# A change to a kernel

A Trainium2 kernel in raw Bass. Each change is traced through the code before it is run; then its result is given, and at the end why.

## The inputs

From the reference program:

~~~python
D_MODEL = 1024
BATCH = 1
SEQ = 512
DEPTH = 2
DEC_BATCH = 8
DEC_SEQ = 4
PAST_LEN = 4096
PAGE_SIZE = 128
N_A_LAYERS = DEPTH // 2
N_B_LAYERS = DEPTH - N_A_LAYERS
CONV_WIDTH = 31
D_FF = 4 * D_MODEL
N_HEADS = 8
QK_NOPE_DIM = 128
QK_ROPE_DIM = 64
V_HEAD_DIM = 128
Q_LORA = 768
KV_LORA = 256
ROPE_BASE = 10000.0
Q_BLOCK = 128
RMS_EPS = 1e-6
LN_EPS = 1e-5
ATTN_SCALE = (QK_NOPE_DIM + QK_ROPE_DIM) ** -0.5
kernel_name = 'yoco_conformer_conv_mla_decoder_step'
_drawn_inputs = setup_inputs
def setup_inputs(seed: int = 0) -> dict:
    key = jax.random.key(seed)
    ks = iter(jax.random.split(key, 40))
    f32 = jnp.float32
    n_pages = PAST_LEN // PAGE_SIZE
    n_used = DEC_BATCH * n_pages
    n_phys = (n_used * 5) // 4
    def nrm(shape, scale):
        return jax.random.normal(next(ks), shape, f32) * scale
    def gain(shape):
        return 1.0 + nrm(shape, 0.05)
    na, nbl = N_A_LAYERS, N_B_LAYERS
    d = D_MODEL
    page_table = jax.random.permutation(next(ks), n_phys)[:n_used].reshape(DEC_BATCH, n_pages).astype(jnp.int32)
    return {
        'x_prompt': nrm((BATCH, SEQ, d), 1.0),
        'x_sample': nrm((DEC_BATCH, DEC_SEQ, d), 1.0),
        'state_conv': nrm((na, DEC_BATCH, CONV_WIDTH - 1, d), 0.5),
        'cache_ckv': nrm((n_phys, PAGE_SIZE, KV_LORA), 1.0),
        'cache_kpe': nrm((n_phys, PAGE_SIZE, QK_ROPE_DIM), 1.0),
        'page_table': page_table,
        'g_mix': gain((DEPTH, d)),
        'g_ffn': gain((DEPTH, d)),
        'w_up': nrm((DEPTH, d, D_FF), d ** -0.5),
        'w_down': nrm((DEPTH, D_FF, d), 0.5 * D_FF ** -0.5),
        'w_pw1': nrm((na, d, 2 * d), d ** -0.5),
        'b_pw1': nrm((na, 2 * d), 0.02),
        'w_dw': nrm((na, CONV_WIDTH, d), CONV_WIDTH ** -0.5),
        'b_dw': nrm((na, d), 0.02),
        'g_cln': gain((na, d)),
        'b_cln': nrm((na, d), 0.02),
        'w_pw2': nrm((na, d, d), d ** -0.5),
        'b_pw2': nrm((na, d), 0.02),
        'g_kv_in': gain((d,)),
        'w_dkv': nrm((d, KV_LORA), d ** -0.5),
        'g_ckv': gain((KV_LORA,)),
        'w_kr': nrm((d, QK_ROPE_DIM), d ** -0.5),
        'w_uk': nrm((KV_LORA, N_HEADS, QK_NOPE_DIM), KV_LORA ** -0.5),
        'w_uv': nrm((KV_LORA, N_HEADS, V_HEAD_DIM), KV_LORA ** -0.5),
        'w_dq': nrm((nbl, d, Q_LORA), d ** -0.5),
        'g_q': gain((nbl, Q_LORA)),
        'w_uq': nrm((nbl, Q_LORA, N_HEADS * QK_NOPE_DIM), Q_LORA ** -0.5),
        'w_qr': nrm((nbl, Q_LORA, N_HEADS * QK_ROPE_DIM), Q_LORA ** -0.5),
        'w_o': nrm((nbl, N_HEADS * V_HEAD_DIM, d), (N_HEADS * V_HEAD_DIM) ** -0.5),
        'g_final': gain((d,)),
    }
def setup_inputs(seed=0):
    import zlib
    import numpy as np
    out = dict(_drawn_inputs(seed))
    spreads = {}
    factors = {'cache_ckv': 2.77,
     'cache_kpe': 5.254,
     'b_pw1': 2.716,
     'b_cln': 4.382,
     'b_pw2': 2.711,
     'g_q': 8.0}
    for name, (base, spread) in spreads.items():
        noise = np.random.default_rng([zlib.crc32(name.encode()), seed]).standard_normal(out[name].shape)
        drawn = base * np.exp(spread * noise) if base else spread * noise
        out[name] = __import__('jax').numpy.asarray(drawn.astype(out[name].dtype))
    for name, factor in factors.items():
        out[name] = (out[name] * factor).astype(out[name].dtype)
    return out
~~~

## The kernel

This version passes the check below. Parts that the changes do not touch are left out, as marked.

~~~python
from contextlib import ExitStack
import concourse.bass as bass
import numpy as np
from concourse import mybir
F32 = mybir.dt.float32
F32R = mybir.dt.float32r
I32 = mybir.dt.int32
ALU = mybir.AluOpType
ACT = mybir.ActivationFunctionType
AX = mybir.AxisListType
P = 128
D = 1024
DC = D // P
NP = 512
NB, NT = 8, 4
NS = NB * NT
T = NP + NS
HALF = T // 2
# ... lines 19 to 29 left out
NH = 8
ROPE = 64
QL, KL = 768, 256
QC, KC = QL // P, KL // P
# ... lines 34 to 37 left out
CPS = PAST // CK
NCH = NB * CPS
CB = 6
SETS = 4
SK = CK // 2
NSC = NCH // 2
SPB = CPS // 2
# ... lines 45 to 50 left out
VEC, at = {}, 0
# ... lines 52 to 57 left out
CON, at = {}, 0
# ... lines 59 to 62 left out
class Seq:
    def __init__(self, eng, sem, lag=0, n=0):
        self.eng, self.sem, self.n, self.lag, self.term = eng, sem, n - lag, 0, None
    def __call__(self, k=1):
        self.n += k
        if self.term is not None:
            self.eng.wait_ge(self.sem, self.term + self.n)
        elif self.n > 0:
            self.eng.wait_ge(self.sem, self.n)
# ... lines 72 to 76 left out
class Unit:
    def __init__(self, kind, n, nk, block=None, col=0, c=0, m=P):
        self.kind, self.n, self.nk, self.block, self.col, self.c, self.m = kind, n, nk, block, col, c, m
def plan():
    units, blocks = [], []
    def block(name, n, k, cols, dmas=1):
        blocks.append(dict(name=name, n=n, k=k, cols=cols, dmas=dmas, last=None))
# ... lines 84 to 92 left out
    for c in range(DC):
        b = block("pw1", c, DC, 2 * P, 2)
        units.extend([Unit("a", c, DC, b, 0), Unit("g", c, DC, b, P)])
# ... lines 96 to 98 left out
    units.append(Unit("kr", 0, DC, block("kr", 0, DC, P, 2), 0))
    pairs("dq", QC)
    uq = [None]
    def queries(h):
        if h % 2 == 0:
# ... lines 104 to 118 stand in the diff
        if x.block is not None:
            blocks[x.block]["last"] = u
    need = [0, 0]
    for n, b in enumerate(blocks):
        need[n % 2] += 16 * b["dmas"]
        b["landed"] = need[n % 2]
    return units, blocks
def decoder_program(nc, xT, hist, vecs, cons, rope_tab, rows0, page_table, cache_ckv, cache_kpe, w_pw1, w_pw2, w_up, w_down,
                    w_dkv, w_kr, w_dq, w_uq, w_qr, w_uk, w_ukT, w_uv, w_o,
                    o_y, o_convp, o_convs, o_ckv, o_kpe):
    units, blocks = plan()
    NU = len(units)
    at_u = {}
    for u, un in enumerate(units):
        at_u.setdefault((un.kind, un.n, un.c), u)
    U_PW2, U_KV, U_KR, U_DQ = at_u["pw2", 0, 0], at_u["dkv", 0, 0], at_u["kr", 0, 0], at_u["dq", 0, 0]
    U_WO = at_u["wo", 0, 0]
# ... lines 136 to 139 left out
    with ExitStack() as ctx:
        def sb(name, shape, dt=F32, to=ctx):
            return to.enter_context(nc.sbuf_tensor(name, shape, dt))
        def sem(name):
            return ctx.enter_context(nc.semaphore(name))
        x = sb("x", [P, DC, T])
        mh, ml = sb("mh", [P, DC, T], F32R), sb("ml", [P, DC, T], F32R)
        raw = sb("raw", [P, 2, DC * 2 * P])
        wh, wl = sb("wh", [P, 2, D], F32R), sb("wl", [P, 2, D], F32R)
        t0, t1 = sb("t0", [P, T]), sb("t1", [P, T])
        sq = sb("sq", [P, 2, T])
        acc = sb("acc", [P, T])
        rstd = sb("rstd", [P, T])
        vec, con = sb("vec", [P, NVEC]), sb("con", [P, NCON])
        qs = sb("qs", [P, KC + 2, NB, NS])
# ... lines 155 to 160 left out
        ps = ctx.enter_context(nc.psum_tensor("ps", [P, 8, 512], F32))
        first_half = ExitStack()
        xh, xl = sb("xh", [P, DC, T], F32R, first_half), sb("xl", [P, DC, T], F32R, first_half)
# ... lines 164 to 169 left out
        mean, acc2 = sb("mean", [P, T], F32, conv_mem), sb("acc2", [P, T], F32, conv_mem)
        invd = sb("invd", [P, P], F32, conv_mem)
        sm, var, rs = sb("sm", [P, 5, 2], F32, conv_mem), sb("var", [P, 5], F32, conv_mem), sb("rs", [P, 5], F32, conv_mem)
        tap = sb("tap", [P, NB, NT, TAPS], F32, conv_mem)
        conv_mem.close()
        att_mem = ExitStack()
        wukT, wuk = sb("wukT", [P, NH, KL], F32, att_mem), sb("wuk", [P, KC, NH, P], F32, att_mem)
# ... lines 177 to 183 stand in the diff
        kv_mem = ExitStack()
        kv, rk = sb("kv", [P, 3, T], F32, kv_mem), sb("rk", [P, T], F32, kv_mem)
        kv_mem.close()
        pth, ptl = sb("pth", [P, 10 * P], F32R, att_mem), sb("ptl", [P, 10 * P], F32R, att_mem)
        att_mem.close()
# ... lines 189 to 207 left out
        kt = sb("kt", [P, 10, SK], F32, smp_mem)
# ... lines 209 to 216 left out
        s_vec, s_con, s_hist, s_idx, s_att = (sem(n) for n in ("s_vec", "s_con", "s_hist", "s_idx", "s_att"))
        s_x = [sem(f"s_x{i}") for i in range(4)]
        w_in = [sem("w_in0"), sem("w_in1")]
        w_hi, w_lo = sem("w_hi"), sem("w_lo")
        mm, freed = sem("mm"), sem("freed")
        src, hi, lo = sem("src"), sem("hi"), sem("lo")
        sq_src, sq_out, sq_used = sem("sq_src"), sem("sq_out"), sem("sq_used")
        sum_mm, root, recip = sem("sum_mm"), sem("root"), sem("recip")
        setup = sem("setup")
        dve_at, act_at, pool_at = sem("dve_at"), sem("act_at"), sem("pool_at")
        gate_in, gate = sem("gate_in"), sem("gate")
        u_out = sem("u_out")
        diag_out, conv_mm, conv_used = sem("diag_out"), sem("conv_mm"), sem("conv_used")
        part_act, part_dve, fold_mm = sem("part_act"), sem("part_dve"), sem("fold_mm")
        half_sum, half_mm, mean_out = sem("half_sum"), sem("half_mm"), sem("mean_out")
# ... lines 232 to 238 stand in the diff
        pt_mm, pt_hi, pt_lo = sem("pt_mm"), sem("pt_hi"), sem("pt_lo")
        pv_mm, pv_hi, pv_lo = sem("pv_mm"), sem("pv_hi"), sem("pv_lo")
        qn_out, qa_mm = sem("qn_out"), sem("qa_mm")
        c_in = [sem(f"c_in{i}") for i in range(CB)]
        kt_mm, kt_act, kt_dve = sem("kt_mm"), sem("kt_act"), sem("kt_dve")
        ks_mm, ks_max, ks_exp = sem("ks_mm"), sem("ks_max"), sem("ks_exp")
        kp_mm, kp_out = sem("kp_mm"), sem("kp_out")
        ko_mm, ko_out = sem("ko_mm"), sem("ko_out")
        n_mm, n_max, n_exp, n_pt, n_out = (sem(n) for n in ("n_mm", "n_max", "n_exp", "n_pt", "n_out"))
        zeros = sem("zeros")
        e_in, e_diff, e_exp, e_wn, e_fold, e_mm, e_out = (
            sem(n) for n in ("e_in", "e_diff", "e_exp", "e_wn", "e_fold", "e_mm", "e_out"))
        s_mm, s_hi, s_lo = sem("s_mm"), sem("s_hi"), sem("s_lo")
        y_out, y_out2, s_out = sem("y_out"), sem("y_out2"), sem("s_out")
        ident = con[:, CON["ident"]:CON["ident"] + P]
        ones = con[:, CON["ones"]:CON["ones"] + P]
        cos, sin = rope[:, 0, :], rope[:, 1, :]
# ... lines 256 to 266 left out
        def halves(ap):
            return ap.rearrange("p (a b) -> p a b", a=2)
        def acc_of(u):
            return ps[:, 2 * (u % 2):2 * (u % 2) + 2, 0:HALF]
        def f32(ap):
            return ap.bitcast(F32)
# ... lines 273 to 278 left out
        def keys_at(n):
            return ps[:, RING[n % 4], :]
# ... lines 281 to 288 left out
        qns = acc[:, 0:NH * NS].rearrange("p (h s) -> p h s", s=NS)
        def weight(w, u):
            un = units[u]
            return w[:, u % 2, 0:un.nk * un.m].rearrange("p (c m) -> p c m", c=un.nk)
        def weight_raw(u):
            un = units[u]
            if un.kind == "uk":
                return wuk[:, :, un.n, :]
            if un.kind == "uv":
                return wuv[:, :, 2 * un.n:2 * un.n + 2, :].rearrange("p c h m -> p c (h m)")
            b = blocks[un.block]
            place = raw[:, un.block % 2, 0:b["k"] * b["cols"]].rearrange("p (c m) -> p c m", c=b["k"])
            return place[:, :, un.col:un.col + P]
        NORMS = [DC, DC, DC, DC, KC, QC, DC, DC]
# ... lines 303 to 309 stand in the diff
            def place_of(n):
                b = blocks[n]
                return raw[:, n % 2, 0:b["k"] * b["cols"]].rearrange("p (c m) -> p c m", c=b["k"])
# ... lines 313 to 380 left out
        def _(pool):
# ... lines 382 to 426 left out
            def gather(j):
                if j >= CB:
                    pool.wait_ge(ko_mm, 1 + (j - CB) // 2 + 1)
                at = rows[:, j // CPS, j % CPS:j % CPS + 1]
# ... lines 431 to 460 left out
            for c in range(DC - YP, DC):
                pf.tensor_tensor(yo[:, c, :], yo[:, c, :], rstd[:, :], ALU.mult).then_inc(y_out2, 1)
        @block.scalar
        def _(act):
            af = nc.scalar
# ... lines 466 to 468 left out
            def load_roots():
                af.activation(eps[:, 2:3], eps[:, 0:1], ACT.Sqrt).then_inc(act_at, 1)
                own()
            def high(u, landed=None, over=None):
# ... lines 473 to 477 left out
                if u >= 2:
                    act.wait_ge(mm, u - 1 if over is None else over)
                af.activation(weight(wh, u), weight_raw(u), ACT.Copy).then_inc(w_hi, 1)
            def ahead(u):
                if u + 2 < NU:
                    high(u + 2)
            def split_hi(dst, a, scale=1.0):
                af.activation(dst, a, ACT.Copy, scale=scale).then_inc(hi, 1)
            nsq = [0]
            def square(a):
                lo_sq()
                af.activation(sq[:, nsq[0] % 2, :], a, ACT.Square).then_inc(sq_out, 1)
                nsq[0] += 1
            def root_of(dim, e=0, to=None):
# ... lines 492 to 500 stand in the diff
                    square(v[:, k, :])
            def partial(c):
                act.wait_ge(conv_mm, c + 1)
                if c > 0:
                    act.wait_ge(fold_mm, c)
                for i in range(2):
                    af.activation(vst[:, i, :], ps[:, conv_bank(c) + i, :], ACT.Copy).then_inc(part_act, 1)
# ... lines 508 to 521 left out
            for c in range(DC):
# ... lines 523 to 526 left out
                af.activation(t1[:, :], t1[:, :], ACT.Sigmoid, bias=V("b_pw1", DC + c)).then_inc(gate, 1)
# ... lines 528 to 544 left out
            def new_x(u, dst, g):
                ahead(u)
                c = units[u].n
                act.wait_ge(freed, u + 1)
# ... lines 549 to 571 left out
            act.wait_ge(mm, U_KV)
            for c in range(KC):
                ahead(U_KV + c)
                for k in range(c * DC // KC, (c + 1) * DC // KC):
                    split_hi(mh[:, k, :], x[:, k, :], V("g_mix1", k))
            for c in range(KC):
                act.wait_ge(freed, U_KV + c + 1)
                square(kv[:, c, :])
            def low_rank(c):
                ahead(U_DQ + c)
                act.wait_ge(freed, U_DQ + c + 1)
                split_hi(xh[:, c, :], t0[:, :], V("g_q", c))
# ... lines 584 to 590 stand in the diff
            src_(3)
            for c in range(KC):
                split_hi(kh[:, c, :], kv[:, c, 0:NP])
            for part in (slice(0, 64), slice(64, P)):
                at = slice(0, 2) if part.start == 0 else slice(2, 4)
                split_hi(kr[part, at, :], kv[part, KC, 0:NP].unsqueeze(1).to_broadcast([64, 2, NP]))
            af.activation(k_new[:, :, :], kv[:, :, NP:T], ACT.Copy).then_inc(kcopy, 1)
            for c in range(2, QC):
# ... lines 599 to 609 stand in the diff
                for e in range(2):
                    for half in range(2):
                        af.activation(
                            qs[64 * half:64 * half + 64, KC + half, :, NT * (2 * n + e):NT * (2 * n + e + 1)],
# ... lines 614 to 633 stand in the diff
                    p = pr[:, POFF[i]:POFF[i] + P * (i + 1)]
# ... lines 635 to 641 stand in the diff
            rotary(0)
            rotary_samples(0)
            project(0)
            for h in range(NH):
                softmax()
                if h + 1 < NH:
                    if (h + 1) % 2 == 0:
                        rotary((h + 1) // 2)
# ... lines 650 to 676 stand in the diff
            def folded_out(b):
# ... lines 678 to 684 stand in the diff
                              accum_out=stn[:, n, 1:2]).then_inc(n_exp, 1)
            keys(0, (4, 6))
            act.wait_ge(n_pt, 1)
            af.activation(pn[:, :, :].rearrange("p a b -> p (a b)"), ps[0:NS, 5, 0:2 * P], ACT.Copy).then_inc(n_out, 1)
            keys(0, (8,))
            for i in range(NSC):
# ... lines 691 to 698 left out
                af.activation(pts[:, :, :].rearrange("p a b -> p (a b)"), ps[:, 5, :], ACT.Copy).then_inc(kp_out, 1)
# ... lines 700 to 705 left out
            af.activation(mh[:, :, NP:T], ps[:, 5, 0:NH * NS].rearrange("p (h s) -> p h s", s=NS), ACT.Copy).then_inc(s_hi, 1)
# ... lines 707 to 710 left out
            for c in range(DC):
                u = LASTF[1] + DC + c
                ahead(u)
                act.wait_ge(freed, u + 1)
                square(x[:, c, :])
                af.activation(yo[:, c, :], x[:, c, :], ACT.Copy, scale=V("g_final", c)).then_inc(y_in, 1)
            root_of(D)
        @block.vector
        def _(dve):
# ... lines 720 to 722 left out
            def link(ins):
                ins.then_inc(dve_at, 1)
                own()
# ... lines 726 to 748 left out
            def scaled(u, dst):
                dve.wait_ge(mm, u + 1)
                df.tensor_tensor(halves(dst), acc_of(u), halves(rstd[:, :]), ALU.mult).then_inc(freed, 1)
                dve.wait_ge(freed, u + 1)
# ... lines 753 to 923 left out
            nrot = [0]
            def turn(dst):
                nrot[0] += 4
                dve.wait_ge(s_att, 64)
                dve.wait_ge(rot, nrot[0])
                df.tensor_tensor(t1[:, :], t1[:, :], sin, ALU.mult).then_inc(dve_at, 1)
                df.tensor_tensor(t0[:, :], t0[:, :], cos, ALU.mult).then_inc(dve_at, 1)
                own(2)
                df.tensor_tensor(dst, t0[:, :], t1[:, :], ALU.add).then_inc(src, 1)
# ... lines 933 to 940 left out
            dve.wait_ge(src, FB * DC + 1)
            low_rank(0)
            reciprocal(rk[:, :])
            for c in range(KC):
                df.scalar_tensor_tensor(kv[:, c, :], kv[:, c, :], V("g_ckv", c), rk[:, :], ALU.mult, ALU.mult).then_inc(src, 1)
# ... lines 946 to 948 left out
            for c in range(KC):
                low(kl[:, c, :], kv[:, c, 0:NP], kh[:, c, :])
            hi_(2)
            nlo[0] += 2
            df.tensor_tensor(kr[0:64, 2, :], kv[0:64, KC, 0:NP], f32(kr[0:64, 0, :]), ALU.subtract).then_inc(lo, 1)
            df.tensor_tensor(kr[64:P, 1, :], kv[64:P, KC, 0:NP], f32(kr[64:P, 2, :]), ALU.subtract).then_inc(lo, 1)
            for c in range(2, QC):
                low_rank(c)
                add_square(False)
# ... lines 958 to 965 stand in the diff
                df.tensor_tensor(xl[0:64, QC, 0:NP], t0[64:P, 0:NP], f32(xl[64:P, QC, 0:NP]), ALU.subtract).then_inc(lo, 1)
            def project(h):
                if h > 0:
                    low_done()
                    dve.wait_ge(qn_out, h)
                scaled(PROJ[h], tq)
                low(xl[:, QC + 1, :], tq, xh[:, QC + 1, :])
                df.tensor_copy(qns[:, h, :], tq[:, NP:T]).then_inc(qn_out, 1)
            khi_, vhi_ = Seq(dve, k_hi), Seq(dve, v_hi)
# ... lines 975 to 988 stand in the diff
                for i in (3, 2, 1, 0):
                    sc_()
                    df.tensor_tensor_reduce(out=prob(i), in0=ps[:, SBANK[i], 0:P * (i + 1)], in1=mask_prompt(i), scale=-SCALE, scalar=BIG,
                                            op0=ALU.add, op1=ALU.min, accum_out=stat[:, 0, i:i + 1]).then_inc(sc_max, 1)
            def normed():
                exp_(4)
                link(df.reciprocal(stat[:, 2, :], stat[:, 1, :]))
# ... lines 996 to 1003 stand in the diff
                softmax()
                normed()
                if h + 1 < NH:
# ... lines 1007 to 1009 left out
                for g in range(3):
                    pth_()
                    df.tensor_tensor(ptl[:, TGROUPS[g]], ps[:, 4 + g, 0:TGROUPS[g].stop - TGROUPS[g].start], f32(pth[:, TGROUPS[g]]),
# ... lines 1013 to 1028 stand in the diff
                dve.wait_ge(zeros, 5)
                at, g = SPB * (b % 2), NS * (b % SETS)
                for s in range(SETS):
                    df.tensor_copy(e_g[:, s, :, :], st[NS * s:NS * (s + 1), at:at + SPB, :]).then_inc(e_in, 1)
                df.tensor_copy(e_g[:, SETS, 0, :], stn[g:g + NS, b // SETS, :]).then_inc(e_in, 1)
            def folds(b):
# ... lines 1035 to 1037 left out
                for s in range(SETS):
                    df.tensor_tensor(fold_w[NS * s:NS * (s + 1), b % 2, :, :], ident32.unsqueeze(1).to_broadcast([NS, SPB, NS]),
                                     wn[:, s, :].unsqueeze(2).to_broadcast([NS, SPB, NS]), ALU.mult).then_inc(e_fold, 1)
                g = b % SETS
                df.tensor_scalar(fold_new[NS * g:NS * (g + 1), g, :], ident32, wn[:, SETS, 0:1], None, ALU.mult).then_inc(e_fold, 1)
            def weights(b):
                dve.wait_ge(e_in, (SETS + 1) * (b + 1))
                link(df.tensor_reduce(e_m[:, 0:1], e_g[:, :, :, 0], AX.XY, ALU.max))
                df.tensor_scalar(e_d[:, :, :], e_g[:, :, :, 0], e_m[:, 0:1], None, ALU.subtract).then_inc(e_diff, 1)
                dve.wait_ge(e_exp, b + 1)
                link(df.tensor_tensor(e_t[:, :, :], e_w[:, :, :], e_g[:, :, :, 1], ALU.mult))
                link(df.tensor_reduce(e_m[:, 1:2], e_t[:, :, :], AX.XY, ALU.add))
                link(df.reciprocal(e_m[:, 2:3], e_m[:, 1:2]))
                if b > 0:
                    dve.wait_ge(e_fold, (SETS + 1) * b)
                df.tensor_scalar(wn[:, :, :], e_w[:, :, :], e_m[:, 2:3], None, ALU.mult).then_inc(e_wn, 1)
            def values_out(i):
                dve.wait_ge(ko_mm, i + 2)
# ... lines 1056 to 1067 stand in the diff
                    df.tensor_copy(onew[:, :, :].rearrange("p a b -> p (a b)"), ps[:, 6, :]).then_inc(ko_out, 1)
                else:
                    values_out(i - 1)
                if i >= SPB and i % SPB == 0:
# ... lines 1072 to 1074 left out
                m = st[:, i % SETS, 0:1]
                link(df.tensor_reduce(m, ps[:, 3 + i % 2, :], AX.X, ALU.max))
                df.tensor_scalar(nmx[:, i % SETS:i % SETS + 1], m, -SCALE, None, ALU.mult).then_inc(ks_max, 1)
# ... lines 1078 to 1086 stand in the diff
                new_x(U_WO + c, xl2, xh2, "g_ffn1")
            reciprocal()
            mlp(1)
            for c in range(DC):
                u = LASTF[1] + DC + c
                dve.wait_ge(mm, u + 1)
                df.tensor_tensor(halves(x[:, c, :]), acc_of(u), halves(x[:, c, :]), ALU.add).then_inc(freed, 1)
# ... lines 1094 to 1097 left out
            for c in range(DC - YP):
                df.tensor_tensor(yo[:, c, :], yo[:, c, :], rstd[:, :], ALU.mult).then_inc(y_out, 1)
        @block.tensor
        def _(pe):
            tf = nc.tensor
            lo_, root_ = Seq(pe, lo), Seq(pe, root, 1)
            nsum = [0]
            def begin(u, split=None, free=None):
                pe.wait_ge(w_lo, u + 1 if split is None else split)
                if u >= 2:
                    pe.wait_ge(freed, u - 1 if free is None else free)
            def product(u, ah, al, fresh=False, split=None, free=None, cols=None):
                begin(u, split, free)
                hw, lw = weight(wh, u), weight(wl, u)
                nk = units[u].nk
                cols = cols or [(h, slice(h * HALF, (h + 1) * HALF), HALF) for h in range(2)]
                for k in range(nk):
                    if fresh:
                        lo_()
                    for n, (w, a) in enumerate(((hw, ah), (hw, al), (lw, ah))):
                        for bank, part, width in cols:
                            m = tf.matmul(ps[:, 2 * (u % 2) + bank, 0:width], w[:, k, :], a[:, k, part],
                                          start=(k == 0 and n == 0), stop=(k == nk - 1 and n == 2))
                m.then_inc(mm, 1)
            def sums():
                nsum[0] += 1
                pe.wait_ge(sq_used, sum(NORMS[:nsum[0]]))
                root_()
                for h in range(2):
                    m = tf.matmul(ps[:, 6 + h, 0:HALF], ones, acc[:, h * HALF:(h + 1) * HALF], start=True, stop=True)
                m.then_inc(sum_mm, 1)
# ... lines 1129 to 1208 left out
            for j in range(5):
                at = slice(0, P) if j < 4 else slice(P - NS, P)
# ... lines 1211 to 1234 left out
            sums()
            product(U_KV + 1, xh, xl)
            product(U_KR, xh, xl)
            lo_(DC)
            product(U_DQ, mh, ml)
            sums()
            for c in range(1, QC):
                product(U_DQ + c, mh, ml)
# ... lines 1243 to 1254 stand in the diff
                m.then_inc(mm, 1)
            def scores(h):
                lo_(3 if h % 2 == 0 else 1)
                pe.wait_ge(freed, UK[h] + 1)
                e = h % 2
                for i in (3, 2, 1, 0):
                    if i == 0 and h > 0:
                        pe.wait_ge(pv_lo, h)
                    q, n = slice(i * P, (i + 1) * P), P * (i + 1)
                    out = ps[:, SBANK[i], 0:n]
                    tf.matmul(out, xh[:, QC + 1, q], knh[:, 0:n], start=True, stop=False)
                    tf.matmul(out, xh[:, QC + 1, q], knl[:, 0:n], start=False, stop=False)
                    tf.matmul(out, xl[:, QC + 1, q], knh[:, 0:n], start=False, stop=False)
                    qr = (xh, xl)[e][:, QC, q]
                    tf.matmul(out, qr, kr[:, 3 * e, 0:n], start=False, stop=False)
                    tf.matmul(out, qr, kr[:, 2 - e, 0:n], start=False, stop=True).then_inc(sc_mm, 1)
            def turned(h):
                pe.wait_ge(pr_out, 4 * h + 4)
                for j in range(4):
                    for i in range(j, 4):
                        at = (3 * P if j == 3 else 0) + (i - j) * P
                        at = at - P if j == 3 else at
                        m = tf.transpose(ps[:, 4 + min(j, 2), at:at + P],
                                         pr[:, POFF[i] + j * P:POFF[i] + (j + 1) * P], ident)
# ... lines 1279 to 1325 stand in the diff
                for g in groups:
                    j, k = 2 * i + g // 5, g % 5
                    if k == 0:
                        pe.wait_ge(c_in[j % CB], 32 * (j // CB + 1))
                    n = 10 * i + g
                    if n >= 4:
                        pe.wait_ge((kt_act, kt_dve)[n % 2], (n - 4) // 2 + 1)
                    for q in range(4):
                        a = (rotaries(j)[:, 2 * q * ROPE:2 * (q + 1) * ROPE] if k == 4 else
# ... lines 1335 to 1340 stand in the diff
                pe.wait_ge(kt_dve, 5 * (i + 1))
                for c in range(3):
                    for s in range(SETS):
                        q = qs[:, c if c < KC else KC + s % 2, b, :]
                        k = kt[:, 5 * (s // 2) + (2 * (s % 2) + c if c < KC else 4), :]
                        m = tf.matmul(ps[NS * s:NS * (s + 1), 3 + i % 2, :], q, k, start=(c == 0), stop=(c == 2))
# ... lines 1347 to 1374 left out
            def probs_turned(i):
# ... lines 1376 to 1378 left out
                for q in range(SETS):
                    m = tf.transpose(ps[:, 5, q * P:(q + 1) * P], ss[:, q * P:(q + 1) * P], ident)
                m.then_inc(kp_mm, 1)
            def values(i):
                pe.wait_ge(kp_out, i + 1)
                pe.wait_ge(ko_out, i + 1)
                for q in range(SETS):
                    for s in range(SETS):
                        r = 2 * q + s % 2
# ... lines 1388 to 1397 stand in the diff
            for i in range(NSC):
                if i >= SPB and i % SPB == 1:
# ... lines 1400 to 1419 stand in the diff
def kernel(x_prompt, x_sample, state_conv, cache_ckv, cache_kpe, page_table, g_mix, g_ffn, w_up, w_down,
           w_pw1, b_pw1, w_dw, b_dw, g_cln, b_cln, w_pw2, b_pw2, g_kv_in, w_dkv, g_ckv, w_kr, w_uk, w_uv,
           w_dq, g_q, w_uq, w_qr, w_o, g_final):
# ... lines 1423 to 1425 left out
    features = lambda a: n(a).reshape(-1, P).T
# ... lines 1427 to 1442 left out
    ins = dict(
# ... lines 1444 to 1452 left out
    ins = {k: np.ascontiguousarray(a) for k, a in ins.items()}
# ... lines 1454 to 1465 left out
~~~

## The check

Each version is built for the chip and then run in the instruction-level simulator with its race detector on. The run must end, and the outputs must be finite and agree with the reference within bounds. A version can fail by a data race, a semaphore race, a deadlock, NaN or inf, wrong values, a read of memory that it has not written, or a refusal by the build. The simulator fills memory that was never written with NaN and refuses most reads of bytes that still belong to an earlier tile.

## Change 1, to the kernel above

~~~diff
--- before.py
+++ after.py
@@ -104,15 +104,14 @@
             units.append(Unit("qr", h // 2, QC, block("qr", h // 2, QC, P), 0))
             uq[0] = block("uq", h, QC, 2 * P)
         units.append(Unit("uq", h, QC, uq[0], (h % 2) * P))
-    def keys_values(h):
-        units.append(Unit("uk", h, KC))
-        if h % 2 == 0:
-            units.append(Unit("uv", h // 2, KC, m=2 * P))
-    keys_values(0)
+    units.append(Unit("uk", 0, KC))
+    units.extend([Unit("uv", 0, KC, c=a, m=2 * P) for a in range(2)])
     queries(0)
     for h in range(1, NH):
         queries(h)
-        keys_values(h)
+        units.append(Unit("uk", h, KC))
+        if (h + 1) // 2 < NH // 2:
+            units.append(Unit("uv", (h + 1) // 2, KC, c=(h + 1) % 2, m=2 * P))
     pairs("wo", DC)
     mlp(1)
     for u, x in enumerate(units):
@@ -177,7 +176,7 @@
         kh, kl = sb("kh", [P, KC, NP], F32R, att_mem), sb("kl", [P, KC, NP], F32R, att_mem)
         kr = sb("kr", [P, 4, NP], F32R, att_mem)
         knh, knl = sb("knh", [P, NP], F32R, att_mem), sb("knl", [P, NP], F32R, att_mem)
-        vh, vl = sb("vh", [P, 2, 4, 2 * P], F32R, att_mem), sb("vl", [P, 2, 4, 2 * P], F32R, att_mem)
+        vv = sb("vv", [P, 2, 2, 4, 2 * P], F32R, att_mem)
         pr = sb("pr", [P, 10 * P], F32, att_mem)
         rope = sb("rope", [P, 2, T], F32, att_mem)
         stat = sb("stat", [P, 3, 4], F32, att_mem)
@@ -232,7 +231,7 @@
         stat_in, mean_mm, small_mm, var_out, rs_out, rs_mm = (
             sem(n) for n in ("stat_in", "mean_mm", "small_mm", "var_out", "rs_out", "rs_mm"))
         y_in = sem("y_in")
-        rot = sem("rot")
+        rot, cos_out = sem("rot"), sem("cos_out")
         kcopy = sem("kcopy")
         vn_mm, k_hi, v_hi = sem("vn_mm"), sem("k_hi"), sem("v_hi")
         sc_mm, sc_max, pr_exp, pr_out = sem("sc_mm"), sem("sc_max"), sem("pr_exp"), sem("pr_out")
@@ -303,7 +302,7 @@
         PROJ = [at_u["uq", h, 0] for h in range(NH)]
         QR = [at_u["qr", n, 0] for n in range(NH // 2)]
         UK = [at_u["uk", h, 0] for h in range(NH)]
-        UV = [at_u["uv", n, 0] for n in range(NH // 2)]
+        UV = [[at_u["uv", n, a] for a in range(2)] for n in range(NH // 2)]
         block = ctx.enter_context(nc.Block())
         @block.sync
         def _(sp):
@@ -492,9 +491,11 @@
                 root_in()
                 af.activation(halves(to or rstd[:, :]), SUMS, ACT.Sqrt, bias=eps[:, e:e + 1],
                               scale=1.0 / dim).then_inc(root, 1)
-            def rotate():
+            def rotate(u):
                 for k in range(4):
-                    af.activation(t1[32 * k:32 * k + 32, :], t0[32 * (k ^ 1):32 * (k ^ 1) + 32, :], ACT.Copy).then_inc(rot, 1)
+                    to, of = slice(32 * k, 32 * k + 32), slice(32 * (k ^ 1), 32 * (k ^ 1) + 32)
+                    a = t0[of, :] if u == U_KR else ps[of, 2 * (u % 2):2 * (u % 2) + 2, 0:HALF]
+                    af.activation(t1[to, :] if u == U_KR else halves(t1[to, :]), a, ACT.Copy).then_inc(rot, 1)
             def squares_after(c):
                 for k in STAT_AFTER.get(c, ()):
                     sq_in()
@@ -584,7 +585,7 @@
                 square(t0[:, :])
             ahead(U_KR)
             act.wait_ge(freed, U_KR + 1)
-            rotate()
+            rotate(U_KR)
             low_rank(0)
             root_of(KL, 0, rk[:, :])
             low_rank(1)
@@ -599,11 +600,12 @@
                 low_rank(c)
             def rotary(n):
                 ahead(QR[n])
-                act.wait_ge(freed, QR[n] + 1)
-                rotate()
+                act.wait_ge(cos_out, n + 1)
+                rotate(QR[n])
                 src_()
                 split_hi(xh[0:64, QC, 0:NP], t0[0:64, 0:NP])
                 split_hi(xl[64:P, QC, 0:NP], t0[64:P, 0:NP])
+                ahead(PROJ[2 * n])
             def rotary_samples(n):
                 if n == 0:
                     act.wait_ge(zeros, 2)
@@ -614,20 +616,32 @@
                             t0[64 * e:64 * e + 64, NP:T].rearrange("p (b t) -> p b t", t=NT),
                             ACT.Copy).then_inc(kcopy, 1)
             def project(h):
-                ahead(PROJ[h])
+                if h % 2 == 1:
+                    ahead(PROJ[h])
                 act.wait_ge(freed, PROJ[h] + 1)
                 split_hi(xh[:, QC + 1, :], tq)
             def keys_high(h):
                 ahead(UK[h])
                 act.wait_ge(mm, UK[h] + 1)
                 af.activation(knh[:, :], ps[:, 2 * (UK[h] % 2), :], ACT.Copy).then_inc(k_hi, 1)
-            def values_high(n):
-                ahead(UV[n])
-                act.wait_ge(mm, UV[n] + 1)
-                for g in range(2):
-                    af.activation(vh[:, n % 2, 2 * g:2 * g + 2, :].rearrange("p a b -> p (a b)"),
-                                  ps[:, 2 * (UV[n] % 2) + g, :], ACT.Copy).then_inc(v_hi, 1)
+            def values_high(n, a):
+                u = UV[n][a]
+                ahead(u)
+                act.wait_ge(mm, u + 1)
+                af.activation(vv[:, n % 2, 0, 2 * a:2 * a + 2, :].rearrange("p a b -> p (a b)"),
+                              ps[:, 2 * (u % 2), :], ACT.Copy).then_inc(v_hi, 1)
             max_, pt_, pv_ = Seq(act, sc_max), Seq(act, pt_mm), Seq(act, pv_mm)
+            def queries_s():
+                act.wait_ge(qa_mm, 1)
+                for c in range(KC):
+                    af.activation(qs[:, c, :, :].rearrange("p b (h t) -> p h b t", t=NT),
+                                  ps[:, 3, c * NH * NS:(c + 1) * NH * NS].rearrange("p (h b t) -> p h b t", h=NH, t=NT), ACT.Copy).then_inc(kcopy, 1)
+            def keys(i, groups):
+                if i >= NSC:
+                    return
+                for g in groups:
+                    act.wait_ge(kt_mm, 10 * i + g + 1)
+                    af.activation(kt[:, g, :], keys_at(10 * i + g), ACT.Copy).then_inc(kt_act, 1)
             def softmax():
                 for i in (3, 2, 1, 0):
                     max_()
@@ -635,7 +649,8 @@
                     af.activation(p, p, ACT.Exp, bias=stat[:, 0, i:i + 1], scale=-1.0,
                                   accum_out=stat[:, 1, i:i + 1]).then_inc(pr_exp, 1)
             keys_high(0)
-            values_high(0)
+            values_high(0, 0)
+            values_high(0, 1)
             act.wait_ge(vn_mm, 1)
             af.activation(v_new[:, :], ps[0:NS, 5, 0:KL], ACT.Copy).then_inc(kcopy, 1)
             root_of(QL)
@@ -650,27 +665,21 @@
                     project(h + 1)
                 if h == 0:
                     act.wait_ge(s_out, 64)
+                if h == NH - 1:
+                    queries_s()
                 for g in range(3):
                     pt_()
                     af.activation(pth[:, TGROUPS[g]], ps[:, 4 + g, 0:TGROUPS[g].stop - TGROUPS[g].start], ACT.Copy).then_inc(pt_hi, 1)
                 if h + 1 < NH:
                     keys_high(h + 1)
-                    if (h + 1) % 2 == 0:
-                        values_high((h + 1) // 2)
+                    if h // 2 + 1 < NH // 2:
+                        values_high(h // 2 + 1, h % 2)
+                else:
+                    keys(0, (0, 2))
                 pv_()
                 af.activation(mh[:, h, 0:NP], ps[:, 7, :], ACT.Copy).then_inc(pv_hi, 1)
                 if h + 1 < NH and (h + 1) % 2 == 0:
                     rotary_samples((h + 1) // 2)
-            act.wait_ge(qa_mm, 1)
-            for c in range(KC):
-                af.activation(qs[:, c, :, :].rearrange("p b (h t) -> p h b t", t=NT),
-                              ps[:, 4, c * NH * NS:(c + 1) * NH * NS].rearrange("p (h b t) -> p h b t", h=NH, t=NT), ACT.Copy).then_inc(kcopy, 1)
-            def keys(i, groups):
-                if i >= NSC:
-                    return
-                for g in groups:
-                    act.wait_ge(kt_mm, 10 * i + g + 1)
-                    af.activation(kt[:, g, :], keys_at(10 * i + g), ACT.Copy).then_inc(kt_act, 1)
             def weights_out(b):
                 act.wait_ge(e_diff, b + 1)
                 af.activation(e_w[:, :, :], e_d[:, :, :], ACT.Exp, scale=SCALE).then_inc(e_exp, 1)
@@ -678,7 +687,6 @@
                 act.wait_ge(e_mm, b + 1)
                 af.activation(os_[:, :, :, NT * b:NT * b + NT].rearrange("p c h t -> p (c h) t"),
                               folded_at(2 * b + 2).rearrange("p (a t) -> p a t", t=NT), ACT.Copy).then_inc(e_out, 1)
-            keys(0, (0, 2))
             act.wait_ge(n_max, 2)
             for n in range(2):
                 af.activation(sn[:, n, :], sn[:, n, :], ACT.Exp, bias=nmxn[:, n:n + 1], scale=SCALE,
@@ -958,8 +966,15 @@
             def rotary(n):
                 if n > 0:
                     dve.wait_ge(kcopy, 2 + 4 * n)
-                scaled(QR[n], t0[:, :])
-                turn(t0[:, :])
+                u = QR[n]
+                nrot[0] += 4
+                dve.wait_ge(mm, u + 1)
+                df.tensor_tensor(halves(t0[:, :]), acc_of(u), halves(cos), ALU.mult).then_inc(cos_out, 1)
+                dve.wait_ge(rot, nrot[0])
+                df.tensor_tensor(t1[:, :], t1[:, :], sin, ALU.mult).then_inc(freed, 1)
+                dve.wait_ge(freed, u + 1)
+                dve.wait_ge(cos_out, n + 1)
+                df.tensor_tensor(t0[:, :], t0[:, :], t1[:, :], ALU.add).then_inc(src, 1)
                 hi_(2)
                 nlo[0] += 2
                 df.tensor_tensor(xh[64:P, QC, 0:NP], t0[0:64, 0:NP], f32(xh[0:64, QC, 0:NP]), ALU.subtract).then_inc(lo, 1)
@@ -975,14 +990,17 @@
             def keys_low(h):
                 khi_()
                 df.tensor_tensor(knl[:, :], ps[:, 2 * (UK[h] % 2), :], f32(knh[:, :]), ALU.subtract).then_inc(freed, 1)
-            def values_low(n):
-                for g in range(2):
-                    vhi_()
-                    at = (slice(None), n % 2, slice(2 * g, 2 * g + 2), slice(None))
-                    ins = df.tensor_tensor(vl[at].rearrange("p a b -> p (a b)"), ps[:, 2 * (UV[n] % 2) + g, :],
-                                           f32(vh[at].rearrange("p a b -> p (a b)")), ALU.subtract)
-                ins.then_inc(freed, 1)
+            def values_low(n, a):
+                vhi_()
+                high, low_ = (vv[:, n % 2, k, 2 * a:2 * a + 2, :].rearrange("p a b -> p (a b)") for k in range(2))
+                df.tensor_tensor(low_, ps[:, 2 * (UV[n][a] % 2), :], f32(high), ALU.subtract).then_inc(freed, 1)
             sc_, exp_, pth_, pvh_ = Seq(dve, sc_mm), Seq(dve, pr_exp), Seq(dve, pt_hi), Seq(dve, pv_hi)
+            def keys(i, groups):
+                if i >= NSC:
+                    return
+                for g in groups:
+                    dve.wait_ge(kt_mm, 10 * i + g + 1)
+                    df.tensor_copy(kt[:, g, :], keys_at(10 * i + g)).then_inc(kt_dve, 1)
             def prob(i):
                 return pr[:, POFF[i]:POFF[i] + P * (i + 1)]
             def softmax():
@@ -996,8 +1014,11 @@
                 for i in (3, 2, 1, 0):
                     df.tensor_scalar(prob(i), prob(i), stat[:, 2, i:i + 1], None, ALU.mult).then_inc(pr_out, 1)
             keys_low(0)
-            values_low(0)
+            values_low(0, 0)
+            values_low(0, 1)
             reciprocal()
+            for table in (cos, sin):
+                link(df.tensor_tensor(table, table, rstd[:, :], ALU.mult))
             rotary(0)
             project(0)
             for h in range(NH):
@@ -1013,16 +1034,12 @@
                                      ALU.subtract).then_inc(pt_lo, 1)
                 if h + 1 < NH:
                     keys_low(h + 1)
-                    if (h + 1) % 2 == 0:
-                        values_low((h + 1) // 2)
+                    if h // 2 + 1 < NH // 2:
+                        values_low(h // 2 + 1, h % 2)
+                else:
+                    keys(0, (1,))
                 pvh_()
                 df.tensor_tensor(ml[:, h, 0:NP], ps[:, 7, :], f32(mh[:, h, 0:NP]), ALU.subtract).then_inc(pv_lo, 1)
-            def keys(i, groups):
-                if i >= NSC:
-                    return
-                for g in groups:
-                    dve.wait_ge(kt_mm, 10 * i + g + 1)
-                    df.tensor_copy(kt[:, g, :], keys_at(10 * i + g)).then_inc(kt_dve, 1)
             def collect(b):
                 dve.wait_ge(ks_exp, SPB * (b + 1))
                 dve.wait_ge(n_exp, 2)
@@ -1056,12 +1073,11 @@
                 if i >= SETS:
                     dve.wait_ge(e_mm, (i - SETS) // SPB + 1)
                 df.tensor_copy(oc[:, i % SETS, :], ps[:, 6, 0:KL]).then_inc(ko_out, 1)
-            keys(0, (1, 3))
             dve.wait_ge(n_mm, 1)
             link(df.tensor_tensor(sn[:, :, :], ps[:, 4, 0:2 * NS].rearrange("p (a b) -> p a b", a=2), mask_new, ALU.min))
             link(df.tensor_reduce(stn[:, :, 0], sn[:, :, :], AX.X, ALU.max))
             df.tensor_scalar(nmxn[:, :], stn[:, :, 0], -SCALE, None, ALU.mult).then_inc(n_max, 2)
-            keys(0, (5, 7, 9))
+            keys(0, (3, 5, 7, 9))
             for i in range(NSC):
                 if i == 0:
                     dve.wait_ge(ko_mm, 1)
@@ -1078,9 +1094,9 @@
                 keys(i + 1, (1, 3, 5, 7, 9))
                 if i % SPB == SPB - 1:
                     collect(i // SPB)
-            values_out(NSC - 1)
             weights(NB - 1)
             folds(NB - 1)
+            values_out(NSC - 1)
             dve.wait_ge(s_hi, 1)
             df.tensor_tensor(ml[:, :, NP:T], ps[:, 5, 0:NH * NS].rearrange("p (h s) -> p h s", s=NS), f32(mh[:, :, NP:T]), ALU.subtract).then_inc(s_lo, 1)
             for c in range(DC):
@@ -1243,12 +1259,12 @@
             whole = [(0, slice(0, NP), NP)]
             def keys_product(h):
                 product(UK[h], kh, kl, cols=whole)
-            def values_product(n):
-                u = UV[n]
+            def values_product(n, a):
+                u = UV[n][a]
                 begin(u)
                 hw, lw = weight(wh, u), weight(wl, u)
-                for j in range(4):
-                    out = ps[:, 2 * (u % 2) + j // 2, (j % 2) * 2 * P:(j % 2 + 1) * 2 * P]
+                for j in (2 * a, 2 * a + 1):
+                    out = ps[:, 2 * (u % 2), (j % 2) * 2 * P:(j % 2 + 1) * 2 * P]
                     for c in range(KC):
                         for m_, (k, w) in enumerate(((kh, hw), (kh, lw), (kl, hw))):
                             m = tf.matmul(out, k[:, c, j * P:(j + 1) * P], w[:, c, :], start=(c == 0 and m_ == 0), stop=(c == KC - 1 and m_ == 2))
@@ -1279,47 +1295,23 @@
                     if j != 2:
                         m.then_inc(pt_mm, 1)
             def outputs(h):
-                pe.wait_ge(freed, UV[h // 2] + 1)
+                pe.wait_ge(freed, UV[h // 2][1] + 1)
                 for j in range(4):
                     if j < 3:
                         pe.wait_ge(pt_lo, 3 * h + j + 1)
                     at = slice(TOFF[j], TOFF[j] + TW[j])
                     out = ps[:, 7, j * P:NP]
-                    v_ = (slice(None), (h // 2) % 2, j, slice((h % 2) * P, (h % 2 + 1) * P))
-                    tf.matmul(out, vh[v_], pth[:, at], start=(j == 0), stop=False)
-                    tf.matmul(out, vh[v_], ptl[:, at], start=False, stop=False)
-                    m = tf.matmul(out, vl[v_], pth[:, at], start=False, stop=(j == 3))
+                    vh, vl = (vv[:, (h // 2) % 2, k, j, (h % 2) * P:(h % 2 + 1) * P] for k in range(2))
+                    tf.matmul(out, vh, pth[:, at], start=(j == 0), stop=False)
+                    tf.matmul(out, vh, ptl[:, at], start=False, stop=False)
+                    m = tf.matmul(out, vl, pth[:, at], start=False, stop=(j == 3))
                 m.then_inc(pv_mm, 1)
-            lo_(6)
-            keys_product(0)
-            values_product(0)
-            for c in range(KC):
-                m = tf.transpose(ps[0:NS, 5, c * P:(c + 1) * P], kv[:, c, NP:T], ident)
-            m.then_inc(vn_mm, 1)
-            lo_(4)
-            product(QR[0], xh, xl)
-            sums()
-            product(PROJ[0], xh, xl)
-            pe.wait_ge(root, 6)
-            pe.wait_ge(kcopy, 2)
-            for h in range(NH):
-                scores(h)
-                if h + 1 < NH:
-                    if (h + 1) % 2 == 0:
-                        product(QR[(h + 1) // 2], xh, xl)
-                    product(PROJ[h + 1], xh, xl)
-                turned(h)
-                if h + 1 < NH:
-                    keys_product(h + 1)
-                    if (h + 1) % 2 == 0:
-                        values_product((h + 1) // 2)
-                outputs(h)
-            pe.wait_ge(qn_out, NH)
-            for c in range(KC):
-                for h in range(NH):
-                    m = tf.matmul(ps[:, 4, (c * NH + h) * NS:(c * NH + h + 1) * NS], wukT[:, h, c * P:(c + 1) * P], qns[:, h, :], start=True, stop=True)
-            m.then_inc(qa_mm, 1)
-            pe.wait_ge(pv_lo, NH)
+            def queries_s():
+                pe.wait_ge(qn_out, NH)
+                for c in range(KC):
+                    for h in range(NH):
+                        m = tf.matmul(ps[:, 3, (c * NH + h) * NS:(c * NH + h + 1) * NS], wukT[:, h, c * P:(c + 1) * P], qns[:, h, :], start=True, stop=True)
+                m.then_inc(qa_mm, 1)
             def keys(i, groups):
                 if i >= NSC:
                     return
@@ -1335,6 +1327,35 @@
                              latents(j)[:, (2 * q + k // 2) * KL + (k % 2) * P:(2 * q + k // 2) * KL + (k % 2 + 1) * P])
                         m = tf.transpose(keys_at(n)[:, q * P:(q + 1) * P], a, ident)
                     m.then_inc(kt_mm, 1)
+            lo_(6)
+            keys_product(0)
+            values_product(0, 0)
+            values_product(0, 1)
+            for c in range(KC):
+                m = tf.transpose(ps[0:NS, 5, c * P:(c + 1) * P], kv[:, c, NP:T], ident)
+            m.then_inc(vn_mm, 1)
+            lo_(4)
+            sums()
+            product(QR[0], xh, xl)
+            product(PROJ[0], xh, xl)
+            pe.wait_ge(root, 6)
+            pe.wait_ge(kcopy, 2)
+            for h in range(NH):
+                scores(h)
+                if h + 1 < NH:
+                    if (h + 1) % 2 == 0:
+                        product(QR[(h + 1) // 2], xh, xl)
+                    product(PROJ[h + 1], xh, xl)
+                if h + 1 == NH:
+                    queries_s()
+                turned(h)
+                if h + 1 < NH:
+                    keys_product(h + 1)
+                    if h // 2 + 1 < NH // 2:
+                        values_product(h // 2 + 1, h % 2)
+                else:
+                    keys(0, range(3))
+                outputs(h)
             def scores_s(i):
                 b = i // SPB
                 pe.wait_ge(kt_act, 5 * (i + 1))
@@ -1388,10 +1409,24 @@
                         m = tf.matmul(ps[NS * s:NS * (s + 1), 6, 0:KL], pts[:, q, NS * s:NS * (s + 1)],
                                       latents(2 * i + s // 2)[:, r * KL:(r + 1) * KL], start=(q == 0), stop=(q == SETS - 1))
                 m.then_inc(ko_mm, 1)
-            keys(0, range(4))
+            def out_first(u, ks):
+                begin(u)
+                hw, lw = weight(wh, u), weight(wl, u)
+                for k in ks:
+                    for n, (w, a) in enumerate(((hw, mh), (hw, ml), (lw, mh))):
+                        tf.matmul(ps[:, 2 * (u % 2), 0:HALF], w[:, k, :], a[:, k, 0:HALF],
+                                  start=(k == 0 and n == 0), stop=(k == DC - 1 and n == 2))
+            def out_second(u):
+                hw, lw = weight(wh, u), weight(wl, u)
+                for k in range(DC):
+                    for n, (w, a) in enumerate(((hw, mh), (hw, ml), (lw, mh))):
+                        m = tf.matmul(ps[:, 2 * (u % 2) + 1, 0:HALF], w[:, k, :], a[:, k, HALF:T],
+                                      start=(k == 0 and n == 0), stop=(k == DC - 1 and n == 2))
+                m.then_inc(mm, 1)
             pe.wait_ge(kcopy, 2 + 4 * NH // 2 + KC)
             scores_new()
-            keys(0, range(4, 8))
+            pe.wait_ge(pv_lo, NH)
+            keys(0, range(3, 8))
             probs_new()
             keys(0, range(8, 10))
             values_new()
@@ -1400,20 +1435,29 @@
                     pe.wait_ge(e_out, i // SPB)
                 scores_s(i)
                 keys(i + 1, range(6))
+                if i == NSC - 1:
+                    out_first(U_WO, range(6))
                 probs_turned(i)
                 keys(i + 1, range(6, 10))
                 if i >= SPB and i % SPB == 0:
                     folded(i // SPB - 1)
+                if i == NSC - 1:
+                    out_first(U_WO, range(6, DC))
                 values(i)
+            out_first(U_WO + 1, range(3))
             folded(NB - 1)
+            out_first(U_WO + 1, range(3, 5))
             pe.wait_ge(e_out, NB)
             pe.wait_ge(kp_out, NSC)
             for h in range(NH):
                 for k in range(KC):
                     m = tf.matmul(ps[:, 5, h * NS:(h + 1) * NS], wuv[:, k, h, :], os_[:, k, h, :], start=(k == 0), stop=(k == KC - 1))
             m.then_inc(s_mm, 1)
+            out_first(U_WO + 1, range(5, DC))
             pe.wait_ge(s_lo, 1)
-            for c in range(DC):
+            for c in range(2):
+                out_second(U_WO + c)
+            for c in range(2, DC):
                 product(U_WO + c, mh, ml)
             mlp(1, xh2, xl2)
             sums()
~~~

### Trace

1. Hunks in order.
- plan: units become uk0, uv(0,0), uv(0,1), qr0, uq0, then per h: queries, uk h, one uv half.
- `vh`, `vl` merge into `vv`, same bytes.
- New semaphore `cos_out`; `UV` becomes a nested list.
- ACT `rotate(u)` reads PSUM `acc_of(u)` for qr units; `rotary` waits `cos_out`; `ahead(PROJ[2n])` moves into `rotary`.
- ACT `values_high(n, a)`: one bank. `queries_s` reads bank 3 inside h=7; `keys(0,(0,2))` moves into h=7.
- DVE `rotary` rewritten (`cos_out`, `rot`, `freed`, `src`); `values_low(n, a)`; `cos`, `sin` multiplied by `rstd` in place; `keys(0,(1,))` early; `values_out(NSC-1)` later.
- PE: `values_product(n, a)`, `sums()` before `product(QR[0])`, `queries_s` into bank 3, `keys(0, range(3))` before `outputs(7)`, `pv_lo` wait moved, `out_first`/`out_second` for U_WO and U_WO+1.

2. Unit order. With K = UK[0]: K, K+1, K+2 (uv0), K+3 qr0, K+4 uq0, K+5 uq1, K+6 uk1, K+7 uv(1,0) (h=1: n=1, c=0), K+8 qr1, K+9 uq2, K+10 uk2, K+11 uv(1,1) (h=2: n=1, c=1). h=5 gives (3,0), h=6 gives (3,1), h=7 has 4<4 false. PE at loop h=0 runs PROJ1, `keys_product(1)`, `values_product(1,0)`; at h=1 QR1, PROJ2, uk2, `values_product(1,1)`; h=6 has 3+1<4 false. The sequences agree. Each DVE unit adds one to `freed`: `rotary` once on the `sin` multiply, `values_low` once. `v_hi` gets one increment and one `vhi_()` per half. `ahead` is called once per unit in order: QR[n], PROJ[2n] in `rotary`, odd PROJ in `project`.

3. Does `ahead(PROJ[2n])` inside `rotary` block? For n=1, u=K+9, `high(K+11)` waits `mm >= K+10`, the PROJ2 product. PE issues it right after QR1; `begin` needs `freed >= K+8` (uv(1,0), done) and `w_lo >= K+10`, whose high copy was issued at `ahead(K+7)`. The lines that issue the low split are left out. No cycle among the printed waits.

4. `vv` slots. `values_high(1,0)` at h=0 writes slot 1, unread so far. At h=2, `values_high(2,0)` writes slot 0, last read by `outputs(1)`. ACT passed `pv_()` for h=1 earlier, so `pv_mm >= 2` closes it; DVE follows through `vhi_()`. `outputs(h)` waits `freed >= UV[h//2][1]+1`, both halves. At h=0 that is K+3, met by `values_low(0,1)`.

5. Bank conflict in `rotary`? DVE reads `acc_of(u)` and increments `cos_out`; ACT waits `cos_out >= n+1` before reading the same banks. ACT's four reads increment `rot`; DVE waits `rot`, then increments `freed`, which releases the banks to unit u+2. Counts: `turn` for U_KR sets `nrot` to 4, n=0 waits 8, n=3 waits 20, and ACT's total is 4+16=20. The PSUM source slice has 32 partitions starting at a quadrant, shape [32,2,HALF], matching `halves(t1[to, :])`; ScalarE may read PSUM.

6. `t0`, `t1` reuse. ACT's write of `t1` at n follows `cos_out` n+1. The previous reader is DVE's add at n-1, which incremented `src`, and ACT waited `src_()` for it in `rotary(n-1)`. The add waits `freed >= u+1` and `cos_out >= n+1`, both its inputs. DVE's write of `t0` for n>0 waits `kcopy >= 2+4n`, as before; its own subtractions from `t0` incremented `lo`, and PE's `lo_(3)` in `scores` precedes the `mm` that DVE waits on. At n=0 ACT's `square(t0)` precedes `root_of(QL)`, which `reciprocal()` follows.

7. Scaling. Rotation permutes partitions and `rstd` is per column, equal on all partitions by the `ones` matmul, so folding it into the tables is the same product. The tables are scaled once, after `turn` for U_KR used them; that use was followed by `own(2)`. `link` orders each table write before its read. Is `rstd` ready for the multiply on the same engine? `reciprocal`'s body is left out. The printed consumer `scalar_tensor_tensor(... rk ...)` comes straight after `reciprocal(rk[:, :])` with no wait line between them, which points to the wait sitting inside `reciprocal`. `s_att` was already waited in the first `turn`.

8. `sums()` ahead of `product(QR[0])`. It waits `sq_used` for the QC squares and `root_()`, neither dependent on qr0. DVE needs `rstd` before `freed` K+4, and PE supplies the sum first. No cycle.

9. `queries_s` into bank 3. Bank 3 is the second bank of odd units and may be an `SBANK` entry; `SBANK` is left out. PE waits `qn_out >= 8`, from DVE `project(7)` in loop h=6, then writes bank 3 after `scores(7)` with no `sc_max` wait. If a score sat in bank 3 it would be overwritten unordered. `product` for QR/PROJ writes banks 0 to 3 right after `scores(h)` with only `begin` waits, so scores lie in banks 4 to 7; `pv_lo` at i=0 ties `SBANK[0]` to bank 7. The last readers of bank 3: PROJ7's `scaled`, if odd, precedes `qn_out` 8 with `freed` waited. UK7 uses bank `2*(u%2)` only, and it is freed before `scores(7)`. ACT reads bank 3 after `qa_mm`, before `pt_()` for h=7; PE issues `queries_s` before `turned(7)`. `kcopy` reaches 2+16+2=20, equal to `2 + 4*NH//2 + KC` = 2+16+2.

10. Early `keys(0, range(3))`. PE writes `RING[0..2]`, a constant left out, between `turned(7)` and `outputs(7)`. Banks 3 and 4 hold `scores_s`, 5 `pts`, 6 values, which leaves 0, 1, 2, 7 for four ring entries; group 3 is held behind `pv_lo >= NH`, consistent with `RING[3]` = 7. Banks 0 to 2 are free at h=7 by `freed >= UK[7]+1`. Group 0 waits `c_in[0]`; the gather's other waits are left out. `kt` lives in `smp_mem`, allocated after `att_mem.close()`. Does it overlap `pth`, `ptl`, `vv` or `xh`, still read by `outputs(7)` while ACT writes `kt[:,0]`, `kt[:,2]` before `pv_()`? The allocation lines are left out, so the offset cannot be formed. The merge into `vv` keeps all offsets.

11. `scores_new` now precedes `pv_lo >= NH`. DVE reads its result in bank 4, last read by `pt_lo` group 0, which `outputs(7)` waited on. DVE's `keys(0,(1,))` precedes `pvh_()`, and PE issues those keys before `outputs(7)`. Group 4 waits `kt_act >= 1`, group 7 waits `kt_dve >= 2` (group 3, after `n_max`); `n_mm` comes from `scores_new`, issued earlier.

12. `out_first`. At i=NSC-1 `keys(i+1)` is empty and `scores_s` waited `kt_act`, `kt_dve >= 5*NSC`, so ring banks are drained. The two units use banks 0 and 2, second halves 1 and 3. Columns 0:272 lie below NP=512, written under `pv_lo >= 8`. Could `folded(NB-1)` start a group in bank 0 or 2 while U_WO+1 is open? `folded_at` is left out; `folded(b)` runs while the ring and banks 5, 6 are busy, and `pe.wait_ge(e_out, i // SPB)` before `scores_s` places it in banks 3/4. `out_second` writes banks 1, 3 after `e_out >= NB` and `s_lo`. `begin(U_WO+1)` waits `freed >= U_WO`, met by UK7; its weights came from `ahead(UK[7])`. `mm` rises in unit order.

13. `values_out(NSC-1)` after `folds`. If `folded(NB-1)` reads `oc` it needs `ko_out`; its waits are left out. No later PE write to bank 6 precedes `s_lo`.

14. Weighing. No printed line yields a certain fault; counts and banks close. The riskiest new access is the early write of `kt` during `outputs(7)`, which rests on unprinted allocation; next is bank 3 in `queries_s`, closed by `pe.wait_ge(qn_out, NH)` and `act.wait_ge(qa_mm, 1)`. A data race is the likeliest failure if one occurs; the forecast is a pass.

Verdict before the run: it passes the check (chance of passing: 62 in 100).

### Result

The version passed the check. It also gave the right result on a Trainium2 chip.

## Why change 1 passed

A near version failed with a data race:

~~~text
PsumBankConflict: PSUM bank conflict (core 0): DVE READ(ps) and the earlier Activation READ(ps) both use PSUM bank 0, partitions 0-31, and nothing orders them: the earlier instruction is Activation instruction #276 and engine DVE is only synchronized with Activation instructions through #273.
Prior Instruction I-1548 : ACT Activation out=[dt.float32@t1_set+17408:[[544, 32], [1, 544]]] in=[dt.float32@ps_set:[[4096, 32], [512, 2], [1, 272]], 0, 1, 0] func=ActivationFunctionType.Copy  update:S[rot]++1
[cut]
~~~

From that version to this one:

~~~diff
--- before.py
+++ after.py
@@ -232,5 +232,5 @@
             sem(n) for n in ("stat_in", "mean_mm", "small_mm", "var_out", "rs_out", "rs_mm"))
         y_in = sem("y_in")
-        rot = sem("rot")
+        rot, cos_out = sem("rot"), sem("cos_out")
         kcopy = sem("kcopy")
         vn_mm, k_hi, v_hi = sem("vn_mm"), sem("k_hi"), sem("v_hi")
@@ -601,5 +601,5 @@
             def rotary(n):
                 ahead(QR[n])
-                act.wait_ge(mm, QR[n] + 1)
+                act.wait_ge(cos_out, n + 1)
                 rotate(QR[n])
                 src_()
@@ -970,8 +970,9 @@
                 nrot[0] += 4
                 dve.wait_ge(mm, u + 1)
-                link(df.tensor_tensor(halves(t0[:, :]), acc_of(u), halves(cos), ALU.mult))
+                df.tensor_tensor(halves(t0[:, :]), acc_of(u), halves(cos), ALU.mult).then_inc(cos_out, 1)
                 dve.wait_ge(rot, nrot[0])
                 df.tensor_tensor(t1[:, :], t1[:, :], sin, ALU.mult).then_inc(freed, 1)
                 dve.wait_ge(freed, u + 1)
+                dve.wait_ge(cos_out, n + 1)
                 df.tensor_tensor(t0[:, :], t0[:, :], t1[:, :], ALU.add).then_inc(src, 1)
                 hi_(2)
~~~

The tightest place is the new `rotary`, where two engines read the same PSUM banks of unit `QR[n]`: DVE through `acc_of(u)` in the `cos` multiply, and ACT through `ps[of, ...]` in `rotate`. Before the change ACT read `t0` in SBUF.

The rule comes from the Trainium skill, "PSUM — Partial Sum Buffer": two engines on one bank and quadrant at once collide, read against read included, and colliding readers can get wrong data. The message applies the same rule.

In the near version both engines waited only on `mm >= QR[n] + 1`, so the matmul released them together. The message names I-1548, an ACT copy of PSUM partitions 0-31 into `t1` at offset 17408 = 32 × 544, that is partition 32. This is `rotate` at k=1. The DVE read is not printed; it is likely the `cos` multiply.

Here that multiply ends in `.then_inc(cos_out, 1)` and ACT runs `act.wait_ge(cos_out, n + 1)` before `rotate(QR[n])`, so DVE's read completes before ACT's four reads. `dve.wait_ge(rot, nrot[0])` precedes the `freed` increment, so PE rewrites the banks only after ACT has finished. `dve.wait_ge(cos_out, n + 1)` replaces the dropped `link` and orders the write of `t0` before the add. The near version on a chip: not run.

The trace in hindsight. The forecast was right. Step 5 decided it, closing the two-engine PSUM read with `cos_out`; step 14 did not rank that access among the riskiest.

Step 10 is false in "keeps all offsets": the total is unchanged, but slot 1's high part, read by `outputs(7)`, moves from element 1024 to 2048 of the merged region, and slot 0's low part from 2048 to 1024. Step 10 is also wrong to list `xh` among the tensors that `outputs(7)` reads: its printed body reads only `vv`, `pth` and `ptl`.

Steps 3, 7 and 13 rested on left-out lines; steps 9, 10 and 12 inferred `SBANK`, `RING` and `folded_at`. The pass settles those doubts for this run: the early `kt` writes, bank 3 in `queries_s`, and `folded` beside the open `out_first` group raised no race and gave right values.

To carry over. When a change makes ScalarE read a PSUM result directly that VectorE also reads, check that one reader waits on the other's completion; a shared wait on the matmul's semaphore leaves two reads of one bank and quadrant unordered. Check too that the increment releasing the bank follows the last reader.
